# Job pacing of the gate and turn-in steps after each fast GLU column group in the S5 layer

A Trainium2 kernel in Tile, reviewed for correctness before it was run.

## The reference

~~~python
import math
import jax, jax.numpy as jnp
from jax import lax
import numpy as np
D_MODEL = 2048
BATCH = 1
SEQ = 256
DEPTH = 2
N_EVEN = (DEPTH + 1) // 2
N_ODD = DEPTH // 2
SSD_WIDTH = D_MODEL
SSD_HEAD_DIM = 64
SSD_HEADS = SSD_WIDTH // SSD_HEAD_DIM
SSD_GROUPS = 4
SSD_STATE = 128
SSD_CONV = 4
SSD_CHUNK = 256
SSD_CONV_DIM = SSD_WIDTH + 2 * SSD_GROUPS * SSD_STATE
ATT_HEADS = 16
ATT_HEAD_DIM = 128
ATT_WIDTH = ATT_HEADS * ATT_HEAD_DIM
MOBA_BLOCK = 256
MOBA_TOPK = 3
MOBA_Q_CHUNK = 64
ROPE_THETA = 500000.0
ROPE_DIM = ATT_HEAD_DIM // 4
_Z_END = SSD_WIDTH
_XBC_END = _Z_END + SSD_CONV_DIM
_DT_END = _XBC_END + SSD_HEADS
_Q_END = _DT_END + ATT_WIDTH
_K_END = _Q_END + ATT_WIDTH
_V_END = _K_END + ATT_WIDTH
IN0_WIDTH = _V_END + ATT_WIDTH
SPLITS0 = (_Z_END, _XBC_END, _DT_END, _Q_END, _K_END, _V_END)
MIX0_WIDTH = SSD_WIDTH + ATT_WIDTH
S5_WIDTH = D_MODEL
S5_GROUP = 16
S5_GROUPS = S5_WIDTH // S5_GROUP
S5_STATE = 64
S5_SCAN_CHUNK = 128
S5_C_STD = 0.5
DEEPNORM_ALPHA = (2 * DEPTH) ** 0.25
DEEPNORM_BETA = (8 * DEPTH) ** -0.25
LN_EPS = 1e-5
RMS_EPS = 1e-5
NEG_INF = -1e30
kernel_name = 'hybrid_ssd_moba_s5_deepnorm'
def layer_norm(x, g, b):
    xf = x.astype(jnp.float32)
    mu = jnp.mean(xf, axis=-1, keepdims=True)
    var = jnp.mean(jnp.square(xf - mu), axis=-1, keepdims=True)
    y = (xf - mu) * lax.rsqrt(var + LN_EPS) * g.astype(jnp.float32) + b.astype(jnp.float32)
    return y.astype(x.dtype)
def rms_norm(x, g):
    xf = x.astype(jnp.float32)
    return xf * lax.rsqrt(jnp.mean(jnp.square(xf), axis=-1, keepdims=True) + RMS_EPS) * g.astype(jnp.float32)
def causal_depthwise_conv(x, w, b):
    k = w.shape[0]
    y = lax.conv_general_dilated(x, w[:, None, :].astype(x.dtype), window_strides=(1,),
                                 padding=[(k - 1, 0)], dimension_numbers=('NWC', 'WIO', 'NWC'),
                                 feature_group_count=x.shape[-1])
    return y + b.astype(x.dtype)
def segsum(a):
    t = a.shape[-1]
    cs = jnp.cumsum(a, axis=-1)
    diff = cs[..., :, None] - cs[..., None, :]
    return jnp.where(jnp.tril(jnp.ones((t, t), dtype=bool)), diff, -jnp.inf)
def ssd_chunked_scan(x, a, b, c):
    bsz, s, h, p = x.shape
    g, n = b.shape[-2:]
    r = h // g
    pad = (-s) % SSD_CHUNK
    x = jnp.pad(x, ((0, 0), (0, pad), (0, 0), (0, 0)))
    a = jnp.pad(a, ((0, 0), (0, pad), (0, 0)))
    b = jnp.pad(b, ((0, 0), (0, pad), (0, 0), (0, 0)))
    c = jnp.pad(c, ((0, 0), (0, pad), (0, 0), (0, 0)))
    nc, l = (s + pad) // SSD_CHUNK, SSD_CHUNK
    x = x.reshape(bsz, nc, l, g, r, p)
    a = a.reshape(bsz, nc, l, g, r).transpose(0, 3, 4, 1, 2)
    b = b.reshape(bsz, nc, l, g, n)
    c = c.reshape(bsz, nc, l, g, n)
    a_cum = jnp.cumsum(a, axis=-1)
    decay = jnp.exp(segsum(a))
    cb = jnp.einsum('bclgn,bcsgn->bcgls', c, b)
    y_diag = jnp.einsum('bcgls,bgrcls,bcsgrp->bclgrp', cb, decay, x)
    decay_to_end = jnp.exp(a_cum[..., -1:] - a_cum)
    states = jnp.einsum('bclgn,bgrcl,bclgrp->bcgrpn', b, decay_to_end, x)
    states = jnp.concatenate([jnp.zeros_like(states[:, :1]), states], axis=1)
    chunk_decay = jnp.exp(segsum(jnp.pad(a_cum[..., -1], ((0, 0), (0, 0), (0, 0), (1, 0)))))
    states = jnp.einsum('bgrzc,bcgrpn->bzgrpn', chunk_decay, states)[:, :-1]
    y_off = jnp.einsum('bclgn,bcgrpn,bgrcl->bclgrp', c, states, jnp.exp(a_cum))
    y = (y_diag + y_off).reshape(bsz, nc * l, h, p)
    return y[:, :s]
def apply_partial_rotary(x, pos):
    half = ROPE_DIM // 2
    inv_freq = ROPE_THETA ** (-(jnp.arange(half, dtype=jnp.float32) * 2.0 / ROPE_DIM))
    ang = pos.astype(jnp.float32)[:, None] * inv_freq[None, :]
    cos = jnp.cos(ang)[None, :, None, :]
    sin = jnp.sin(ang)[None, :, None, :]
    xr = x[..., :ROPE_DIM].astype(jnp.float32)
    x1, x2 = xr[..., :half], xr[..., half:]
    rot = jnp.concatenate([x1 * cos - x2 * sin, x1 * sin + x2 * cos], axis=-1)
    return jnp.concatenate([rot.astype(x.dtype), x[..., ROPE_DIM:]], axis=-1)
def moba_attention(q, k, v):
    bsz, s, h, dh = q.shape
    s_pad = -(-s // MOBA_BLOCK) * MOBA_BLOCK
    padw = ((0, 0), (0, s_pad - s), (0, 0), (0, 0))
    q, k, v = jnp.pad(q, padw), jnp.pad(k, padw), jnp.pad(v, padw)
    nb = s_pad // MOBA_BLOCK
    n_sel = min(MOBA_TOPK, nb - 1)
    scale = dh ** -0.5
    kb = k.reshape(bsz, nb, MOBA_BLOCK, h, dh).transpose(0, 3, 1, 2, 4)
    vb = v.reshape(bsz, nb, MOBA_BLOCK, h, dh).transpose(0, 3, 1, 2, 4)
    k_mean = jnp.mean(kb.astype(jnp.float32), axis=3)
    b_ix = jnp.arange(bsz)[:, None, None]
    h_ix = jnp.arange(h)[None, None, :]
    blk_ids = jnp.arange(nb)
    def query_chunk(ci):
        start = ci * MOBA_Q_CHUNK
        blk = start // MOBA_BLOCK
        qc = lax.dynamic_slice_in_dim(q, start, MOBA_Q_CHUNK, axis=1).astype(jnp.float32)
        qpos = start + jnp.arange(MOBA_Q_CHUNK)
        blk_start = blk * MOBA_BLOCK
        k_own = lax.dynamic_slice_in_dim(k, blk_start, MOBA_BLOCK, axis=1).astype(jnp.float32)
        v_own = lax.dynamic_slice_in_dim(v, blk_start, MOBA_BLOCK, axis=1).astype(jnp.float32)
        kpos = blk_start + jnp.arange(MOBA_BLOCK)
        s_own = jnp.einsum('bqhd,bkhd->bqhk', qc, k_own) * scale
        causal = (kpos[None, :] <= qpos[:, None])[None, :, None, :]
        s_own = jnp.where(causal, s_own, NEG_INF)
        if n_sel == 0:
            p = jax.nn.softmax(s_own, axis=-1)
            return jnp.einsum('bqhk,bkhd->bqhd', p, v_own).astype(q.dtype)
        gate = jnp.einsum('bqhd,bhnd->bqhn', qc, k_mean)
        gate = jnp.where((blk_ids < blk)[None, None, None, :], gate, NEG_INF)
        _, top_i = lax.top_k(gate, n_sel)
        valid = jnp.arange(n_sel) < blk
        scores = []
        for r in range(n_sel):
            k_r = kb[b_ix, h_ix, top_i[..., r]].astype(jnp.float32)
            s_r = jnp.einsum('bqhd,bqhkd->bqhk', qc, k_r) * scale
            scores.append(jnp.where(valid[r], s_r, NEG_INF))
        scores.append(s_own)
        p = jax.nn.softmax(jnp.concatenate(scores, axis=-1), axis=-1)
        out = jnp.einsum('bqhk,bkhd->bqhd', p[..., n_sel * MOBA_BLOCK:], v_own)
        for r in range(n_sel):
            v_r = vb[b_ix, h_ix, top_i[..., r]].astype(jnp.float32)
            out = out + jnp.einsum('bqhk,bqhkd->bqhd', p[..., r * MOBA_BLOCK:(r + 1) * MOBA_BLOCK], v_r)
        return out.astype(q.dtype)
    out = lax.map(query_chunk, jnp.arange(s_pad // MOBA_Q_CHUNK))
    out = out.transpose(1, 0, 2, 3, 4).reshape(bsz, s_pad, h, dh)
    return out[:, :s]
def ssd_moba_mixer(x, w_in, conv_w, conv_b, dt_bias, a_log, d_skip, norm_g, w_out):
    bsz, s, _ = x.shape
    f32 = jnp.float32
    z, xbc, dt, q, k, v, gate = jnp.split(x @ w_in, SPLITS0, axis=-1)
    xbc = jax.nn.silu(causal_depthwise_conv(xbc, conv_w, conv_b))
    xs, bm, cm = jnp.split(xbc, (SSD_WIDTH, SSD_WIDTH + SSD_GROUPS * SSD_STATE), axis=-1)
    dt = jax.nn.softplus(dt.astype(f32) + dt_bias.astype(f32))
    a = -jnp.exp(a_log.astype(f32))
    xh = xs.astype(f32).reshape(bsz, s, SSD_HEADS, SSD_HEAD_DIM)
    y = ssd_chunked_scan(xh * dt[..., None], dt * a,
                         bm.astype(f32).reshape(bsz, s, SSD_GROUPS, SSD_STATE),
                         cm.astype(f32).reshape(bsz, s, SSD_GROUPS, SSD_STATE))
    y = (y + d_skip.astype(f32)[:, None] * xh).reshape(bsz, s, SSD_WIDTH)
    y_a = rms_norm(y * jax.nn.silu(z.astype(f32)), norm_g).astype(x.dtype)
    pos = jnp.arange(s)
    q = apply_partial_rotary(q.reshape(bsz, s, ATT_HEADS, ATT_HEAD_DIM), pos)
    k = apply_partial_rotary(k.reshape(bsz, s, ATT_HEADS, ATT_HEAD_DIM), pos)
    v = v.reshape(bsz, s, ATT_HEADS, ATT_HEAD_DIM)
    y_b = moba_attention(q, k, v).reshape(bsz, s, ATT_WIDTH) * jax.nn.silu(gate)
    return jnp.concatenate([y_a, y_b], axis=-1) @ w_out
def _linear_recurrence(e1, e2):
    a1, b1 = e1
    a2, b2 = e2
    return a1 * a2, a2 * b1 + b2
def s5_ssm(u, lam_re, lam_im, log_dt, b_re, b_im, c_re, c_im, d_skip):
    bsz, s, w = u.shape
    f32 = jnp.float32
    lam = lax.complex(lam_re.astype(f32), lam_im.astype(f32))
    dt = jnp.exp(log_dt.astype(f32))[:, None]
    lam_bar = jnp.exp(lam * dt)
    b_bar = ((lam_bar - 1.0) / lam)[..., None] * lax.complex(b_re.astype(f32), b_im.astype(f32))
    c_mat = lax.complex(c_re.astype(f32), c_im.astype(f32))
    nch = s // S5_SCAN_CHUNK
    ug = u.astype(f32).reshape(bsz, nch, S5_SCAN_CHUNK, S5_GROUPS, S5_GROUP).transpose(1, 0, 2, 3, 4)
    def step(h, u_blk):
        bu = jnp.einsum('gnm,blgm->blgn', b_bar, u_blk.astype(jnp.complex64))
        bu = bu.at[:, 0].add(lam_bar * h)
        a = jnp.broadcast_to(lam_bar, bu.shape)
        _, hs = lax.associative_scan(_linear_recurrence, (a, bu), axis=1)
        y = jnp.einsum('gmn,blgn->blgm', c_mat, hs).real
        return hs[:, -1], y
    h0 = jnp.zeros((bsz, S5_GROUPS, S5_STATE), jnp.complex64)
    _, ys = lax.scan(step, h0, ug)
    y = ys.transpose(1, 0, 2, 3, 4).reshape(bsz, s, w)
    return (y + d_skip.astype(f32) * u.astype(f32)).astype(u.dtype)
def s5_mixer(x, w_in, lam_re, lam_im, log_dt, b_re, b_im, c_re, c_im, d_skip, w_glu, w_out):
    u, gate = jnp.split(x @ w_in, 2, axis=-1)
    y = jax.nn.gelu(s5_ssm(u, lam_re, lam_im, log_dt, b_re, b_im, c_re, c_im, d_skip))
    ga, gb = jnp.split(y @ w_glu, 2, axis=-1)
    y = ga * jax.nn.sigmoid(gb)
    return (y * jax.nn.silu(gate)) @ w_out
def setup_inputs(seed: int = 0) -> dict:
    key = jax.random.key(seed)
    ks = jax.random.split(key, 24)
    f32 = jnp.float32
    def nrm(k, shape, std):
        return jax.random.normal(k, shape, f32) * std
    x = nrm(ks[0], (BATCH, SEQ, D_MODEL), 1.0)
    in0_w = nrm(ks[1], (N_EVEN, D_MODEL, IN0_WIDTH), D_MODEL ** -0.5)
    conv_w = nrm(ks[2], (N_EVEN, SSD_CONV, SSD_CONV_DIM), SSD_CONV ** -0.5)
    conv_b = nrm(ks[3], (N_EVEN, SSD_CONV_DIM), 0.01)
    dt0 = jnp.exp(jax.random.uniform(ks[4], (N_EVEN, SSD_HEADS), f32, math.log(1e-3), math.log(1e-1)))
    dt_bias = dt0 + jnp.log(-jnp.expm1(-dt0))
    a_log = jnp.log(jax.random.uniform(ks[5], (N_EVEN, SSD_HEADS), f32, 1.0, 16.0))
    ssd_d = 1.0 + nrm(ks[6], (N_EVEN, SSD_HEADS), 0.1)
    ssd_norm_g = 1.0 + nrm(ks[7], (N_EVEN, SSD_WIDTH), 0.02)
    out0_w = nrm(ks[8], (N_EVEN, MIX0_WIDTH, D_MODEL), DEEPNORM_BETA * MIX0_WIDTH ** -0.5)
    in1_w = nrm(ks[9], (N_ODD, D_MODEL, 2 * S5_WIDTH), D_MODEL ** -0.5)
    s5_lam_re = -0.5 + nrm(ks[10], (N_ODD, S5_GROUPS, S5_STATE), 0.01)
    s5_lam_im = math.pi * jnp.arange(S5_STATE, dtype=f32) + nrm(ks[11], (N_ODD, S5_GROUPS, S5_STATE), 0.01)
    s5_log_dt = jax.random.uniform(ks[12], (N_ODD, S5_GROUPS), f32, math.log(1e-3), math.log(1e-1))
    s5_b_re = nrm(ks[13], (N_ODD, S5_GROUPS, S5_STATE, S5_GROUP), (2 * S5_GROUP) ** -0.5)
    s5_b_im = nrm(ks[14], (N_ODD, S5_GROUPS, S5_STATE, S5_GROUP), (2 * S5_GROUP) ** -0.5)
    s5_c_re = nrm(ks[15], (N_ODD, S5_GROUPS, S5_GROUP, S5_STATE), S5_C_STD)
    s5_c_im = nrm(ks[16], (N_ODD, S5_GROUPS, S5_GROUP, S5_STATE), S5_C_STD)
    s5_d = nrm(ks[17], (N_ODD, S5_WIDTH), 1.0)
    glu_w = nrm(ks[18], (N_ODD, S5_WIDTH, 2 * S5_WIDTH), S5_WIDTH ** -0.5)
    out1_w = nrm(ks[19], (N_ODD, S5_WIDTH, D_MODEL), DEEPNORM_BETA * S5_WIDTH ** -0.5)
    ln_g = 1.0 + nrm(ks[20], (DEPTH, D_MODEL), 0.02)
    ln_b = nrm(ks[21], (DEPTH, D_MODEL), 0.02)
    return {'x': x, 'in0_w': in0_w, 'conv_w': conv_w, 'conv_b': conv_b, 'dt_bias': dt_bias,
            'a_log': a_log, 'ssd_d': ssd_d, 'ssd_norm_g': ssd_norm_g, 'out0_w': out0_w,
            'in1_w': in1_w, 's5_lam_re': s5_lam_re, 's5_lam_im': s5_lam_im, 's5_log_dt': s5_log_dt,
            's5_b_re': s5_b_re, 's5_b_im': s5_b_im, 's5_c_re': s5_c_re, 's5_c_im': s5_c_im,
            's5_d': s5_d, 'glu_w': glu_w, 'out1_w': out1_w, 'ln_g': ln_g, 'ln_b': ln_b}
def reference(x, in0_w, conv_w, conv_b, dt_bias, a_log, ssd_d, ssd_norm_g, out0_w,
              in1_w, s5_lam_re, s5_lam_im, s5_log_dt, s5_b_re, s5_b_im, s5_c_re, s5_c_im,
              s5_d, glu_w, out1_w, ln_g, ln_b):
    for layer in range(DEPTH):
        i = layer // 2
        if layer % 2 == 0:
            h = ssd_moba_mixer(x, in0_w[i], conv_w[i], conv_b[i], dt_bias[i], a_log[i],
                               ssd_d[i], ssd_norm_g[i], out0_w[i])
        else:
            h = s5_mixer(x, in1_w[i], s5_lam_re[i], s5_lam_im[i], s5_log_dt[i], s5_b_re[i],
                         s5_b_im[i], s5_c_re[i], s5_c_im[i], s5_d[i], glu_w[i], out1_w[i])
        x = layer_norm(DEEPNORM_ALPHA * x + h, ln_g[layer], ln_b[layer])
    return x
_drawn_inputs = setup_inputs
def setup_inputs(seed=0):
    import zlib
    import numpy as np
    out = dict(_drawn_inputs(seed))
    spreads = {}
    factors = {'conv_b': 8.0,
     'ssd_d': 2.685,
     'ssd_norm_g': 8.0,
     's5_lam_re': 8.0,
     's5_b_re': 3.141,
     's5_b_im': 3.16,
     's5_c_re': 3.181,
     's5_c_im': 3.121}
    for name, (base, spread) in spreads.items():
        noise = np.random.default_rng([zlib.crc32(name.encode()), seed]).standard_normal(out[name].shape)
        drawn = base * np.exp(spread * noise) if base else spread * noise
        out[name] = __import__('jax').numpy.asarray(drawn.astype(out[name].dtype))
    for name, factor in factors.items():
        out[name] = (out[name] * factor).astype(out[name].dtype)
    return out
~~~

## The kernel before

This version deadlocked:

~~~text
DeadlockException: Deadlock detected!
Tile AB_2085_12595 (needed by I-12596, InstDMACopy from kernel.py::1489) is waiting for a slot of tag 'AB' of pool 'slot' (bufs=1); all of that tag's slots are held by AB_1603_9930.
Tile p2_2055_12413 (needed by I-12414, InstDMACopy from kernel.py::1300) is waiting for a slot of tag 'p2' of pool 'wk1' (bufs=2); all of that tag's slots are held by p2_2053_12409, p2_2054_12411.
Tile turn_1941_11878 (needed by I-11879, InstMatmult from kernel.py::398) is waiting for a slot of tag 'm10' of pool 'main' (bufs=1); all of that tag's slots are held by main_1940_11871.
Tile p1_1969_12009 (needed by I-12011, InstActivation from kernel.py::1401) is waiting for a slot of tag 'p1' of pool 'wk1' (bufs=2); all of that tag's slots are held by p1_1895_11660, p1_1897_11663.
Tile main_1982_12066 (needed by I-12067, InstMatmult from kernel.py::1391) is waiting for a slot of tag 'm00' of pool 'main' (bufs=1); all of that tag's slots are held by main_1908_11717.
Tile more_1983_12070 (needed by I-12071, InstMatmult from kernel.py::1391) is waiting for a slot of tag 'g1' of pool 'gp' (bufs=1); all of that tag's slots are held by more_1909_11721.
Tile more_1984_12074 (needed by I-12075, InstMatmult from kernel.py::1391) is waiting for a slot of tag 'g0' of pool 'gp' (bufs=1); all of that tag's slots are held by more_1910_11725.
[cut]
~~~

Parts that the change does not touch are left out, as marked.

~~~python
import math
from collections import deque
from contextlib import ExitStack
import numpy as np
import concourse.bass as bass
from concourse import mybir
F32 = mybir.dt.float32
F32R = mybir.dt.float32r
AF = mybir.ActivationFunctionType
OP = mybir.AluOpType
PSUM = bass.MemoryType.PSUM
DRAM = bass.MemoryType.DRAM
P = 128
S = 256
D = 2048
KT = D // P
UK = 2
CU = KT // UK
ALPHA = 4.0 ** 0.25
NKEEP = 6
FAST = [2, 3]
STEPS = [0, 1, 4, 2, 5, 6, 3, 7]
WARM0 = 10
FIRST = 3
EPS = 1e-5
NEG = -1e30
SCALE = 128.0 ** -0.5
MAGIC = 12582912.0
# ... lines 29 to 31 left out
PI_LIM = 3.1415925
SLOT = np.array([[8 * (q // 4) + 4 * (q % 2) + 2 * ((q // 2 % 2) ^ h) + q // 2 % 2 for q in range(64)] for h in range(2)])
DUP = np.concatenate([SLOT[:, 4 * b : 4 * b + 4].reshape(-1) for b in range(16)])
GORDER = [16 * h + p + 8 * i for h in range(8) for p in range(8) for i in range(2)]
CONST = {}
PARAM = {}
# ... lines 38 to 43 left out
NCONST = _fields(CONST, [("ident", 128), ("causal", 256), ("tril", 128), ("smask", 4),
                         ("kmask", 16), ("sgn", 2), ("rope", 256)])
NPARAM = _fields(PARAM, [("convw", 96), ("convb", 24), ("normg", 16), ("ln0g", 16), ("ln0b", 16),
# ... lines 47 to 141 left out
def trunk(tc, io, out):
    nc = tc.nc
    V, A, G, T = nc.vector, nc.scalar, nc.gpsimd, nc.tensor
# ... lines 145 to 148 left out
    with ExitStack() as top:
        enter = top.enter_context
        cst = enter(tc.tile_pool(name="cst", bufs=1))
        slot = enter(tc.tile_pool(name="slot", bufs=1))
        st = enter(tc.tile_pool(name="st", bufs=4))
        main = enter(tc.tile_pool(name="main", bufs=1, space=PSUM))
        dram = enter(tc.tile_pool(name="dram", bufs=1, space=DRAM))
        ct = cst.tile([P, NCONST], F32, name="consts")
        pt = cst.tile([P, NPARAM], F32, name="params")
# ... lines 158 to 164 left out
        def aux():
            return auxp.tile([P, 512], F32, tag="aux", name=nm("aux"))
        def big(tag, shape, dt=F32):
            return slot.tile(shape, dt, tag=tag, name=nm(tag))
# ... lines 169 to 206 left out
        def split_to(i):
            while nsplit[0] <= min(i, len(units) - 1):
# ... lines 209 to 214 left out
                raw = st.tile([P, UK, 512], F32, tag="raw", name=nm("raw"))
                if n == 0:
                    wh = st.tile([P, UK, 512], F32R, tag="wh", name=nm("wh"))
                    wl = st.tile([P, UK, 512], F32R, tag="wl", name=nm("wl"))
# ... lines 219 to 234 left out
                wh = pool.tile([P, UK, 512], F32R, tag=th, name=nm("wh"))
                wl = pool.tile([P, UK, 512], F32R, tag=tl, name=nm("wl"))
# ... lines 237 to 263 left out
        def banks():
            turnno[0] += 1
            return [main.tile([P, 512], F32, tag=f"m{turnno[0] % 2}{o}", name=nm("main")) for o in range(2)]
# ... lines 267 to 399 left out
        idle = cst.tile([P, 64], F32R, name="idle")
# ... lines 401 to 409 left out
        wb = [dram.tile([P, 1792], F32, name=f"wb{b}") for b in range(16)]
        qd = dram.tile([4, P, P], F32, name="qd")
        rho = cst.tile([P, 64], F32, name="rho")
        mr0 = cst.tile([P, 2, 4], F32, name="mr0")
        mr1 = cst.tile([P, 2, 4], F32, name="mr1")
        st0 = cst.tile([P, 2, 4, 6], F32, name="st0")
        st1 = cst.tile([P, 2, 5, 6], F32, name="st1")
        ax = enter(ExitStack())
        auxp = ax.enter_context(tc.tile_pool(name="auxp", bufs=4, space=PSUM))
        with ExitStack() as l0:
            wk = l0.enter_context(tc.tile_pool(name="wk", bufs=1))
            pp = l0.enter_context(tc.tile_pool(name="pp", bufs=1))
            def a4(shape, dt=F32):
                return wk.tile(shape, dt, tag="a4", bufs=6, name=nm("a4"))
            def b3(shape):
                return wk.tile(shape, F32, tag="b3", bufs=4, name=nm("b3"))
            def c2(shape):
                return wk.tile(shape, F32, tag="c2", bufs=3, name=nm("c2"))
# ... lines 428 to 453 left out
            def dt_mm():
                wdt = a4([P, KT, 32])
                nc.sync.dma_start(wdt, io["wdt"])
                wdp = wk.tile([P, KT, 64], F32R, tag="a4", bufs=6, name="wdp")
# ... lines 458 to 463 left out
            cumd = dram.tile([32, S], F32, name="cumd")
            dts = wk.tile([P, 2, 32], F32, name="dts")
            cums = wk.tile([P, 2, 32], F32, name="cums")
            cf0 = big("CF", [P, 2, 4096])
            def dt_jobs():
# ... lines 469 to 491 left out
                def soft4():
# ... lines 493 to 496 left out
                    ea = wk.tile([32, 1], F32, name="ea")
# ... lines 498 to 517 left out
            def conv_jobs(ps, ft, f0, acc):
                def tap(f, p):
# ... lines 520 to 527 left out
                    return go
                jobs.extend([tap(f0 + o, p) for o, p in enumerate(ps)])
            def silu_job(dst, acc):
                jobs.append(lambda: A.activation(dst, acc, AF.Silu))
# ... lines 532 to 563 left out
            lam = pp.tile([P, 2, 128, 3], F32, name="lam")
            wri = pp.tile([P, 2, 128], F32, name="wri")
            phi = pp.tile([P, 2, 64], F32, name="phi")
# ... lines 567 to 676 left out
            def block_jobs(b):
# ... lines 678 to 683 left out
                def loads():
                    bc = h["bc"] = pp.tile([P, 4, 8, 16], F32, tag="bc", name=nm("bc"))
                    nc.sync.dma_start(bc.rearrange("p a g m -> p (a g m)"), io["s5bc"][b].rearrange("p a g m -> p (a g m)"))
                    bt = h["bt"] = pp.tile([P, 2, 4, 64], F32, tag="bt", bufs=2, name=nm("bt"))
                    nc.sync.dma_start(bt.rearrange("p r a n -> p (r a n)"), io["s5bt"][b])
                    lt = h["lt"] = pp.tile([P, 4, 2, 64], F32, tag="lt", bufs=2, name=nm("lt"))
# ... lines 690 to 693 left out
                def wides():
                    bc = h["bc"]
                    bb = h["bb"] = pp.tile([P, 8, 16, 4], F32, tag="bb", bufs=2, name=nm("bb"))
                    tm = pp.tile([P, 2, 8, 16], F32, tag="tm", name=nm("tm"))
# ... lines 698 to 702 left out
                def fcs():
                    bc = h["bc"]
                    ft = h["ft"] = pp.tile([P, 8, 16, 4], F32, tag="ft", bufs=2, name=nm("ft"))
                    tm = pp.tile([P, 8, 16, 3], F32, tag="tm", name=nm("tm"))
# ... lines 707 to 712 left out
                def ets():
                    bt, lt = h["bt"], h["lt"]
                    et = pp.tile([P, 4, 2, 64], F32, tag="et", name=nm("et"))
                    te = pp.tile([P, 4, 2, 64], F32, tag="te", name=nm("te"))
# ... lines 717 to 735 left out
                def mts():
                    pk = hk["pk"].rearrange("p (a m t) -> p a m t", m=16, t=4)
                    dc = PR("s5d")[:, 4 * b - 4 : 4 * b + 4].unsqueeze(2).to_broadcast([P, 8, 16])
                    dd = pp.tile([P, 8, 16], F32, tag="tm", name=nm("dd"))
                    om = hk["om"] = pp.tile([P, 8, 16, 4], F32, tag="om", name=nm("om"))
# ... lines 741 to 755 left out
            dt_turn = dts_todo.pop()
            back.extend(dts_todo)
            back.extend([lambda: None, dt_turn, cb_job((0, 1)), cb_job((2, 3))])
            back.extend(trig_jobs() + table_jobs())
            goal[0] = unit[0] + 4 * CU
            xs = cf0[:, 0, :].rearrange("p (t n) -> p t n", t=2)
# ... lines 762 to 779 left out
            ssq = wk.tile([P, S], F32, name="ssq")
            ones = wk.tile([P, P], F32, name="ones")
            G.memset(ssq, 0.0)
            G.memset(ones, 1.0)
            def head_jobs(k):
# ... lines 785 to 818 left out
                def comb():
# ... lines 820 to 823 left out
                    for f in range(2):
                        G.tensor_tensor(ssq, ssq, jk[:, f, :], op=OP.add)
                rest = lambda: None
                return [rest, rest, decay, weigh, apply, comb] if b else [load, rest, decay, weigh]
            four = [{} for _ in range(8)]
            def skewed(lists):
# ... lines 830 to 852 left out
            for j in range(4):
# ... lines 854 to 856 left out
                if j == 0:
                    jobs.extend(held)
                    goal[0] = unit[0] + 6 * CU
                    back.extend(skewed([head_jobs(k) for k in range(16)]))
            yb = {}
            cosb = C("rope")[0:64].unsqueeze(1).to_broadcast([64, 2, S])
# ... lines 863 to 877 left out
            def attn_jobs(g, qT, kT, v, sg):
                for hp in range(2):
                    hold = {}
                    def score(i, hp=hp, hold=hold):
                        def go():
                            h = 2 * hp + i
                            if i == 0:
                                hold["sn"] = b3([P, 2, 384])
                                hold["mx"] = wk.tile([P, 4], F32, tag="mx", bufs=2, name=nm("mx"))
                                hold["sm"] = wk.tile([P, 4], F32, tag="sm", bufs=2, name=nm("sm"))
# ... lines 888 to 914 left out
                    def pv(hp=hp, hold=hold):
# ... lines 916 to 931 left out
                        V.tensor_tensor(ybl[:, f : f + 2, :], sv, ybh[:, f : f + 2, :].bitcast(F32), op=OP.subtract)
                    jobs.extend([score(0), score(1), turn, pv])
            for g in range(4):
                qT = a4([P, 4, S])
# ... lines 936 to 939 left out
                v = a4([P, 2, 512])
                jobs.extend([lambda ps=ps, v=v, t=t: A.activation(v[:, t, :], ps[t], AF.Copy) for t in range(2)])
                if g == 0:
                    finish()
                    back.append(rms_job)
                    back.extend([scale_job(2 * f) for f in range(8)])
                    for b in range(16):
                        back.extend(block_jobs(b) + [phasor_job(b)])
                    goal[0] = unit[0] + 13 * CU + 6 * CU
                sg = a4([P, 4, S])
# ... lines 950 to 995 left out
        with ExitStack() as lt:
            tp = lt.enter_context(tc.tile_pool(name="tp", bufs=1))
            keep[0], keep[1] = tp, range(unit[0] + 2 * CU - NKEEP, unit[0] + 2 * CU)
            jobs.append(lambda ps=ps: res0(tp.tile([P, 2, 512], F32, tag="xr", name="xr2"), ps, 2, (0, 1)))
# ... lines 1000 to 1013 left out
            def shifted(t, f0, engine=A):
                px = tail[t, f0]
                vt = tail[t, f0] = tp.tile([P, 4, P], F32, tag="vt", bufs=2, name=nm("vt"))
# ... lines 1017 to 1028 left out
            def sums(ps, t):
                xr = tp.tile([P, 2, 512], F32, tag="xr", name=nm("xr"))
# ... lines 1031 to 1108 left out
        with ExitStack() as l1:
            wk = l1.enter_context(tc.tile_pool(name="wk1", bufs=2))
            scan = l1.enter_context(ExitStack())
            scanps = l1.enter_context(ExitStack())
            ws = scan.enter_context(tc.tile_pool(name="ws", bufs=2))
            sp = scanps.enter_context(tc.tile_pool(name="sp", bufs=1, space=PSUM))
            turnps = [lambda j: sp.tile([P, 2, 512], F32, tag=("dec", "enc")[j % 2], name=nm("turn"))[:, 0, :]]
            def w1(tag, shape, bufs=2, dt=F32):
                pool = ws if tag in ("ut", "um", "wt", "rt", "ys") else wk
                return pool.tile(shape, dt, tag=tag, bufs=bufs, name=nm(tag))
            ud = [dram.tile([32, 64, 64], F32, name=f"ud{j}") for j in range(4)]
            yd = [dram.tile([32, 64, 64], F32, name=f"yd{j}") for j in range(4)]
# ... lines 1121 to 1123 left out
            def u_first(ps):
                def go():
                    px = sp.tile([P, 2, 512], F32, tag="enc", name=nm("turn"))
# ... lines 1127 to 1161 left out
            def ssm(b):
# ... lines 1163 to 1175 left out
                def enc():
                    px = d["x"] = sp.tile([P, 2, 512], F32, tag="enc", name=nm("enc"))
# ... lines 1178 to 1208 left out
                def dec():
                    wt, u, gt = d["w"], um[b // 2], d["g"]
                    py = d["y"] = sp.tile([P, 2, 512], F32, tag="dec", name=nm("dec"))
# ... lines 1212 to 1264 left out
            sg1 = wk.tile([P, 2, D], F32, tag="sg1", bufs=1, name="sg1")
            for j in range(8):
                if j == 0:
                    jobs.append(u_first(first1))
                elif j < 4:
                    def half(ps, i, j=j):
                        ut = w1("ut", [P, 2, S])
                        u_sum(ps, ut)
                        u_store(ut, j, i)
                    for i in range(2):
                        ps = product_pairs(x1pair)
                        jobs.append(lambda ps=ps, i=i, f=half: f(ps, i))
                else:
                    ps = product("x", x1hl)
                    jobs.append(lambda ps=ps, j=j: [A.activation(sg1[:, t, 512 * j - 2048 : 512 * j - 1536], ps[t], AF.Silu) for t in range(2)])
                if j == 0:
                    back.extend([lambda fs=fs: [f() for f in fs] for t, fs in sorted(steps.items())])
                    goal[0] = unit[0] + 7*CU+10
            def y5hl(k):
                return (y5["h"], y5["l"]), k
            y2 = big("CF", [P, 2, KT, S], F32R)
            y2h, y2l = y2[:, 0], y2[:, 1]
            def turned_in(f0, rows):
                px = turnps[0](f0 // 2)
                with tc.issue_after(lastmm[0].ins):
                    transpose4(px, [rows[o][:, f * P : f * P + P] for f in range(2) for o in range(2)])
                pv = px.rearrange("p (f s c) -> p f s c", f=4, s=4)
                ho, lo = (y[:, f0 : f0 + 2, :].rearrange("p f (t c s) -> p (f t) s c", t=2, s=4) for y in (y2h, y2l))
                A.activation(ho, pv, AF.Copy)
                V.tensor_tensor(lo, pv, ho.bitcast(F32), op=OP.subtract)
            rest = lambda: None
            def residual(j, row):
                sl = slice(512 * j, 512 * j + 512)
                def part(r, op):
                    t = row()
                    nc.gpsimd.dma_start(t, lnrow(r)[:, sl])
                    xv = x1[:, :, sl]
                    return lambda: V.tensor_tensor(xv, xv, t.unsqueeze(1).to_broadcast([P, 2, 512]), op=op)
                return [part(0, OP.mult), part(1, OP.add)]
            def row1():
                return w1("p2", [P, 2, 256]).rearrange("p a n -> p (a n)")
            def glu_jobs(ps, j):
                d = {}
                def gate():
                    sb = w1("gt", [P, 2, 256])
                    t1 = d["t"] = w1("p1", [P, 2, 256])
                    for t in range(2):
                        A.activation(sb[:, t, :], ps[t][:, 256:512], AF.Sigmoid)
                    for t in range(2):
                        V.tensor_tensor(t1[:, t, :], ps[t][:, 0:256], sb[:, t, :], op=OP.mult)
                    V.tensor_tensor(t1, t1, sg1[:, :, 256 * j : 256 * j + 256], op=OP.mult)
                jobs.extend([gate, rest, rest, lambda: turned_in(2 * j, [d["t"][:, o, :] for o in range(2)])])
            def y2hl(k):
                return (y2h, y2l), k
            NF = len(FAST)
            more = {}
            def scanned():
                finish()
                scan.close()
                scanps.close()
                more["p"] = l1.enter_context(tc.tile_pool(name="gp", bufs=1, space=PSUM))
                set0 = more["s"] = 1 - turnno[0] % 2
                turnps[0] = lambda j: main.tile([P, 512], F32, tag=f"m{1 - set0}{1 - j % 2}" if j else f"m{set0}1", name=nm("turn"))
                more["f"] = l1.enter_context(tc.tile_pool(name="fa", bufs=1)).tile([P, 2, NF, 2, 2, P], F32R, name="forms")
                more["x"] = l1.enter_context(tc.tile_pool(name="fx", bufs=1))
                jobs.extend(form_jobs())
            def form_jobs():
                n = NF * 2 * S
                h = {}
                def whole():
                    h["x"] = more["x"].tile([P, NF, 2, 2, P], F32, name="fsum")
                    xv, hv, lv = (m.rearrange("p i f t n -> p (i f t n)") if m is h["x"] else
                                  m[:, 2 * FAST[0] : 2 * FAST[0] + 2 * NF, :].rearrange("p k n -> p (k n)") for m in (h["x"], y5["h"], y5["l"]))
                    V.tensor_tensor(xv, hv.bitcast(F32), lv.bitcast(F32), op=OP.add)
                def sums():
                    x = h["x"]
                    a11, a12, a21, a22 = x[:, :, 0, 0], x[:, :, 1, 0], x[:, :, 0, 1], x[:, :, 1, 1]
                    V.tensor_tensor(a22, a21, a22, op=OP.add)
                    V.tensor_tensor(a21, a11, a21, op=OP.subtract)
                    V.tensor_tensor(a11, a22, a11, op=OP.subtract)
                    V.tensor_tensor(a12, a12, a11, op=OP.subtract)
                def parts():
                    xv, hv, lv = (m.rearrange("p i f t n -> p (i f t n)") for m in (h["x"], more["f"][:, 0], more["f"][:, 1]))
                    A.activation(hv, xv, AF.Copy)
                    V.tensor_tensor(lv, xv, hv.bitcast(F32), op=OP.subtract)
                return [whole, sums, parts]
            product_pair(y5hl, scanned, glu_jobs)
            forms, fx, gp, set0 = more["f"], more["x"], more["p"], more["s"]
            def fast_unit(raws, second):
                def go(n):
                    raw = st.tile([P, UK, 512], F32, tag="raw", name=nm("raw"))
                    lastraw[0] = nc.sync.dma_start(raw.rearrange("p k n -> p (k n)"), units[n])
                    if not second:
                        wh, wl = (st.tile([P, UK, 512], F32R, tag=t, name=nm(t)) for t in ("wh", "wl"))
                        raws[0] = raw
                        split(n, raw, wh, wl)
                        return
                    wh, wl = (fx.tile([P, 1, 512], F32R, tag=t, bufs=2, name=nm(t)) for t in ("bh", "bl"))
                    ra = raws[0]
                    ta, tb = (fx.tile([P, 2, 512], F32, tag="mix", bufs=2, name=nm("mix")) for _ in range(2))
                    V.tensor_tensor(ta, ra, raw[:, 1:2, :].to_broadcast([P, 2, 512]), op=OP.subtract)
                    V.tensor_tensor(tb[:, 0, :], ta[:, 1, :], ra[:, 0, :], op=OP.add)
                    V.tensor_tensor(tb[:, 1, :], raw[:, 0, :], tb[:, 0, :], op=OP.subtract)
                    got = [(wh, wl)]
                    A.activation(wh[:, 0, :], raw[:, 0, :], AF.Copy)
                    V.tensor_tensor(wl[:, 0, :], raw[:, 0, :], wh[:, 0, :].bitcast(F32), op=OP.subtract)
                    for t, pool, bufs in ((ta, fx, 2), (tb, st, 4)):
                        th, tl = (pool.tile([P, UK, 512], F32R, tag=tag, bufs=bufs, name=nm(tag)) for tag in ("wh", "wl"))
                        high = A.activation(th, t, AF.Copy)
                        low = V.tensor_tensor(tl, t, th.bitcast(F32), op=OP.subtract)
                        got.append((th, tl))
                    splits[n] = (high, low)
                    ready[n] = got
                    nsplit[0] += 1
                return go
            tags = {"x": f"m{set0}0", "1": f"m{set0}1", "5": "g3", "6": f"m{1 - set0}0", "7": f"m{1 - set0}1", "2": "g0", "3": "g1", "4": "g2"}
            def glu_group(g, extra=()):
                ps, extra = {}, deque(extra)
                kinds = [k in FAST for k in STEPS]
                f1 = max(i for i in range(CU) if kinds[i])
                def mm(name, x, w, last):
                    start = name not in ps
                    if start:
                        ps[name] = (main if tags[name][0] == "m" else gp).tile([P, 512], F32, tag=tags[name], name=nm("main" if tags[name][0] == "m" else "more"))
                    (xh, xl), (wh, wl) = x, w
                    for i, (l, r) in enumerate(((xh, wh), (xh, wl), (xl, wh))):
                        lastmm[0] = T.matmul(ps[name], l, r, start=start and i == 0, stop=last and i == 2, skip_group_check=True)
                def act(k, t):
                    return [y5[n][:, k, t * P : t * P + P] for n in "hl"]
                def sub(w, j):
                    return [m[:, j, :] for m in w]
                t = {}
                def tile(tag):
                    return w1(tag, [P, 2, 256]).rearrange("p a n -> p (a n)")
                def middle():
                    t["1"], t["3"] = tile("p1"), tile("gt")
                    A.activation(t["1"], ps["1"], AF.Copy)
                    t["2"] = tile("p1")
                def middle1():
                    V.tensor_tensor(t["2"], ps["6"], t["1"], op=OP.add)
                    V.tensor_tensor(t["3"], t["2"], ps["5"], op=OP.subtract)
                def middle2():
                    t["4"] = tile("gt")
                    V.tensor_tensor(t["2"], t["2"], ps["7"], op=OP.add)
                    V.tensor_tensor(t["4"], t["2"], ps["5"], op=OP.subtract)
                def end():
                    V.tensor_tensor(t["4"], ps["x"], t["4"], op=OP.add)
                    A.activation(t["4"], t["4"], AF.Sigmoid)
                    V.tensor_tensor(t["3"], ps["3"], t["3"], op=OP.add)
                    A.activation(t["3"], t["3"], AF.Sigmoid)
                    V.tensor_tensor(t["1"], ps["2"], t["1"], op=OP.add)
                    V.tensor_tensor(t["2"], ps["4"], t["2"], op=OP.add)
                def gate(o):
                    def go():
                        y, s = t["12"[o]], t["34"[o]]
                        V.tensor_tensor(s, s, sg1[:, o, 512 * g : 512 * g + 512], op=OP.mult)
                        V.tensor_tensor(y, y, s, op=OP.mult)
                    return go
                def half(i):
                    return lambda: turned_in(4 * g + 2 * i, [t["12"[o]][:, 256 * i : 256 * i + 256] for o in range(2)])
                def plain(i, x, unit_parts):
                    for name, k, w in unit_parts:
                        mm(name, x[k, int(name in "4x")], w, i == CU - 1 and count[name] == 1)
                        count[name] += 1
                def used(i, k):
                    unit[0] += 1
                    if extra:
                        run(extra.popleft())
                    pump(2 * (CU - 1 - i) + 1 - k)
                for i, (pair, fast) in enumerate(zip(STEPS, kinds)):
                    split_to(unit[0] + 3)
                    x = {(k, o): act(2 * pair + k, o) for k in range(2) for o in range(2)}
                    count = dict.fromkeys("x324", 0)
                    if fast:
                        a, (b, ta, tb) = ready.pop(unit[0]), ready.pop(unit[0] + 1)
                        n = FAST.index(pair)
                        s = {(k, o): [forms[:, m, n, k, o, :] for m in range(2)] for k in range(2) for o in range(2)}
                        parts = [("1", x[0, 0], sub(a, 0)), ("3", s[1, 0], sub(a, 1)), ("2", x[1, 0], sub(b, 0)),
                                 ("5", s[1, 1], sub(ta, 0)), ("7", s[0, 1], sub(ta, 1)),
                                 ("6", s[0, 0], sub(tb, 0)), ("4", x[1, 1], sub(tb, 1))]
                        for name, xv, w in sorted(parts, key=lambda p: "1357264".index(p[0])):
                            mm(name, xv, w, i == f1 and name in "1567")
                        used(i, 0)
                        split_to(unit[0] + 3)
                    else:
                        a = ready.pop(unit[0])
                        pa = [(name, int(name in "3x"), sub(a, int(name in "3x"))) for name in "x324"]
                        if i < CU - 1:
                            plain(i, x, pa)
                            used(i, 0)
                            split_to(unit[0] + 3)
                            b = ready.pop(unit[0])
                        else:
                            b = ready.pop(unit[0] + 1)
                        pb = [(name, 1 - int(name in "3x"), sub(b, int(name in "3x"))) for name in "x324"]
                        if i < CU - 1:
                            plain(i, x, pb)
                        else:
                            plain(i, x, [p for two in zip(pa, pb) for p in two])
                            used(i, 0)
                            split_to(unit[0] + 3)
                    if i == f1:
                        middle()
                        run(middle1)
                        run(middle2)
                    used(i, 1)
                end()
                jobs.extend([gate(0), rest, gate(1), rest, half(0), rest, half(1)])
            base = unit[0]
            for g in (1, 2, 3):
                for i, pair in enumerate(STEPS):
                    raws = [None]
                    for k in range(2):
                        if pair in FAST:
                            special[base + 16 * g - 16 + 2 * i + k] = fast_unit(raws, k)
            for g in (1, 2, 3):
                glu_group(g)
            jobs.extend(residual(0, row1) + residual(1, row1))
            first2 = product("x", y2hl)
        with ExitStack() as l2:
            tp = l2.enter_context(tc.tile_pool(name="tp2", bufs=1))
            tpp = l2.enter_context(tc.tile_pool(name="tpp", bufs=1, space=PSUM))
            keep[0], keep[1] = tp, range(unit[0] + 2 * CU, unit[0] + 3 * CU)
            gb1 = big("AB", [P, 2, D])
            nc.gpsimd.dma_start(gb1[:, 0, :], lnrow(2))
            nc.gpsimd.dma_start(gb1[:, 1, :], lnrow(3))
            def res1(ps, j, t):
                dst = x1[:, t, 512 * j : 512 * j + 512]
                V.scalar_tensor_tensor(dst, dst, ALPHA, ps[t], op0=OP.mult, op1=OP.add)
                V.bn_stats(st1[:, t, j, :], dst)
            for j in range(3):
                if j == 1:
                    for i in (2, 3):
                        jobs.extend(residual(i, lambda: tp.tile([P, 512], F32, tag="row", bufs=2, name=nm("row"))))
                ps = product("x", y2hl, prelude=lambda u: split_to(unit[0] + 3 + u) if j == 2 else None) if j else first2
                for t in range(2):
                    jobs.append(lambda ps=ps, j=j, t=t: res1(ps, j, t))
            def whole(t):
                mr = mr1[:, t]
                def first():
                    res1(ps_t[t], 3, t)
                    norm_stats(st1[:, :, 0:4, :], mr1, t)()
                    V.scalar_tensor_tensor(mr[:, 3:4], mr[:, 0:1], -1.0, mr[:, 2:3], op0=OP.mult, op1=OP.mult)
                def piece(i):
                    def go():
                        sl = slice(576 * i, min(576 * i + 576, D))
                        xv = x1[:, t, sl]
                        if i == 3:
                            A.activation(xv, xv, AF.Identity, bias=mr[:, 3:4], scale=mr[:, 2:3])
                            G.tensor_tensor(xv, xv, gb1[:, 0, sl], op=OP.mult)
                            G.tensor_tensor(xv, xv, gb1[:, 1, sl], op=OP.add)
                        else:
                            V.scalar_tensor_tensor(xv, xv, mr[:, 0:1], gb1[:, 0, sl], op0=OP.subtract, op1=OP.mult)
                            V.scalar_tensor_tensor(xv, xv, mr[:, 2:3], gb1[:, 1, sl], op0=OP.mult, op1=OP.add)
                        (nc.sync if i % 2 else nc.scalar).dma_start(out[t * P : t * P + P, sl], xv)
                    return go
                return [first] + [piece(i) for i in (3, 0, 1, 2)]
            NB = 360
            NV = (640, 304, 384)
            xg = tp.tile([P, 2, NB], F32, name="xg")
            gn = tp.tile([P, 2, NB], F32, name="gn")
            def scaled_row(i):
                def go():
                    sl = slice(NB * i, NB * i + NB)
                    A.activation(gn[:, i, :], gb1[:, 0, sl], AF.Copy, scale=-1.0)
                    V.tensor_tensor(xg[:, i, :], x1[:, 1, sl], gb1[:, 0, sl], op=OP.mult)
                return go
            def last():
                t = 1
                mr = mr1[:, t]
                chain = []
                def then(f, *args, **kw):
                    with ExitStack() as pin:
                        if chain:
                            pin.enter_context(tc.issue_after(chain[-1].ins))
                        chain.append(f(*args, **kw))
                pf = [tpp.tile([P, 512], F32, name=f"tail{i}")[:, 0:NB] for i in range(2)]
                for i in range(2):
                    T.matmul(pf[i], ident, xg[:, i, :], start=True, stop=False)
                low, high = x1[:, t, 1536 : 1536 + S], x1[:, t, 1536 + S :]
                then(V.scalar_tensor_tensor, x1[:, t, 1536:], x1[:, t, 1536:], ALPHA, ps_t[t][t], op0=OP.mult, op1=OP.add)
                then(V.bn_stats, st1[:, t, 3, :], low)
                then(V.tensor_tensor, high, high, ps_t[t][2][:, S:], op=OP.add)
                then(V.bn_stats, st1[:, t, 4, :], high)
                then(V.bn_aggr, mr[:, 0:2], st1[:, t, :, :].rearrange("p a b -> p (a b)"))
                then(V.tensor_scalar, mr[:, 2:3], mr[:, 1:2], EPS, None, op0=OP.add)
                dg = tp.tile([P, 2, P], F32, name="dg")
                first = A.activation(dg[:, 0, :], ident, AF.Copy, scale=mr[:, 0:1])
                with tc.issue_after(first.ins):
                    root = A.activation(mr[:, 3:4], mr[:, 2:3], AF.Sqrt)
                with tc.issue_after(root.ins):
                    A.activation(dg[:, 1, :], ident, AF.Copy, scale=mr[:, 3:4])
                sls = [slice(2 * NB + sum(NV[:i]), 2 * NB + sum(NV[: i + 1])) for i in range(len(NV))]
                def centre(i):
                    xv = x1[:, t, sls[i]]
                    then(V.scalar_tensor_tensor, xv, xv, mr[:, 0:1], gb1[:, 0, sls[i]], op0=OP.subtract, op1=OP.mult)
                def rescale(i):
                    xv = x1[:, t, sls[i]]
                    then(V.scalar_tensor_tensor, xv, xv, mr[:, 2:3], gb1[:, 1, sls[i]], op0=OP.mult, op1=OP.add)
                    nc.sync.dma_start(out[t * P : t * P + P, sls[i]], xv)
                centre(0)
                then(V.reciprocal, mr[:, 2:3], mr[:, 3:4])
                for i in range(2):
                    T.matmul(pf[i], dg[:, 0, :], gn[:, i, :], start=False, stop=False)
                for i in range(2):
                    T.matmul(pf[i], dg[:, 1, :], gb1[:, 1, NB * i : NB * i + NB], start=False, stop=True)
                rescale(0)
                for i in range(1, len(NV)):
                    centre(i)
                    rescale(i)
                for i in range(2):
                    sl = slice(NB * i, NB * i + NB)
                    A.activation(x1[:, t, sl], pf[i], AF.Copy, scale=mr[:, 2:3])
                    nc.scalar.dma_start(out[t * P : t * P + P, sl], x1[:, t, sl])
            ps_t = {}
            def after1(ps, t):
                ps_t[t] = ps
                if t == 0:
                    jobs.extend(whole(0) + [scaled_row(0), scaled_row(1)])
                else:
                    jobs.append(last)
            product_apart(y2hl, CU, CU, after1, spare=lambda: tpp.tile([P, 512], F32, name="part"))
            drain()
def kernel(**inputs):
    import concourse.bacc as _bacc
    import concourse.tile as _tile
    from concourse.bass_utils import run_bass_kernel_spmd as _run
    nc = _bacc.Bacc("TRN2", target_bir_lowering=False, num_devices=1)
    arrays, io = {}, {}
    for name, a in _layout(inputs).items():
        arrays[f"in_{name}"] = np.ascontiguousarray(a)
        io[name] = nc.dram_tensor(f"in_{name}", a.shape, mybir.dt.from_np(a.dtype), kind="ExternalInput").ap()
    out = nc.dram_tensor("out_x", (S, D), F32, kind="ExternalOutput").ap()
    with _tile.TileContext(nc, schedule_with_timeline_sim=True) as tc:
        trunk(tc, io, out)
    r = _run(nc, [arrays], core_ids=[0])
    return r.results[0]["out_x"].reshape(1, S, D)
~~~

## The change

Each GLU group of 512 outputs leaves four result tiles that must be gated, transposed in two halves and written as high and low parts into `y2`. This work is queued as jobs that run between the weight units of the next group. The change drops two of the three idle `rest` jobs. Both gates and both transposes then run in the plain steps at the start of the next group, before its fast products take the PSUM banks that the transposes borrow.

~~~diff
--- before.py
+++ after.py
@@ -1468,9 +1468,9 @@
                         run(middle1)
                         run(middle2)
                     used(i, 1)
                 end()
-                jobs.extend([gate(0), rest, gate(1), rest, half(0), rest, half(1)])
+                jobs.extend([gate(0), gate(1), half(0), rest, half(1)])
             base = unit[0]
             for g in (1, 2, 3):
                 for i, pair in enumerate(STEPS):
                     raws = [None]
~~~

## The check

The check is the build for the chip, then a run in the instruction-level simulator with its race detector on. The run must end, and the outputs must be finite and agree with the reference within bounds. The ways it can end:

A. it passes
B. a data race: two accesses to the same memory (SBUF, PSUM or DRAM) that nothing orders, a PSUM bank conflict among them
C. a semaphore race: a wait that different increments can meet, or an increment or clear that is not ordered with a wait and can change what the wait sees
D. deadlock or hang: instructions wait on each other for ever, whether the build finds the cycle, the simulator stops, or the run times out
E. NaN or inf turns up in an output or on the way
F. wrong values: finite, but they differ from the reference by more than the check allows
G. a read of memory that was never written or still holds another tile's data, or an access out of bounds
H. the build refuses the kernel: no space, an operand or instruction that the hardware rules do not allow, or a check of the builder such as low-precision accumulation
I. the chip stops the program with an error

## The review, before the run

**The old cycle.** With `x` in `m00`, the reported tags give `set0 = 0`, so "6" is `m10` and "7" is `m11`. `half(i)` calls `turnps[0](2g+i)`, so `half(0)` borrows `m11` and `half(1)` borrows `m10`.

The report has `turn_1941` waiting for `m10`, held by `main_1940`. `main_1940` is group 2's "6", and `turn_1941` is `half(1)` of group 1. "6" is freed only by `middle1`, which needs both `p1` slots. Those are `p1_1895` and `p1_1897`, the `t["1"]` and `t["2"]` of group 1, which `half(1)` still has to read. That closes the loop.

**Pump pace, worked out from ids.** `pump` is not shown. "6" is allocated at 11871. Three matmuls for "6" and three for "4" fill 11872 to 11877, and the turn follows at 11878. So `half(1)`, the seventh job, ran in `used(3, 0)`, the seventh call.

Tile ids agree. After "4" (1911) come 24 split tiles (3+3+3+9+3+3), one turn and "1", "5", "7", which puts "6" at 1940. The pace is one job per unit.

**New order.**
- `gate(0)` runs at (0,0), `gate(1)` at (0,1), `half(0)` at (1,0), `rest` at (1,1) and `half(1)` at (2,0).
- The first fast step is i = 3, because `STEPS[3]` is 2.
- `m11` goes old "7", turn, new "7". `m10` goes old "6", turn, new "6".
- The old holders end in `middle2` and `middle1` of the earlier group, before its `end()`. One unit of slack remains: `half(1)` may still slip to (2,1).

**Other slots.**
- `p1` (2): both halves read both tiles and precede the next `middle`. Safe.
- `gt` (2): freed by the two gates. Safe.
- `x`, "2", "3", "4": read by `end()`, which waits on no turn of its own group. Safe.
- `issue_after(lastmm[0].ins)`: at (1,0) and (2,0) this names plain matmuls. They need only splits and banks already freed by the previous `end()`. No back edge.
- `st`, `mix`, `bh`, `bl`: unchanged, and group 1 got through both fast pairs with them.

**After group 3.** Nine jobs (five plus four residuals) spread over the eight units of `first2`. `half(0)` writes k tiles 12 and 13 and `half(1)` writes 14 and 15. Even at one job per unit they run after the third and fifth units, before the units that read them.

`set0 = 1 - turnno[0] % 2` makes the next `banks()` use `m00`/`m01`, provided no `banks()` call follows `scanned`. The borrowed `m10`/`m11` are then not taken by that product. The third residual row waits for the first residual job, which waits on nothing later. `AB` waits only for the last readers of `y5`. Every shown wait follows from the one cycle.

**Values.** `rest` does nothing, and `gate(0)` and `gate(1)` touch different tiles. The fast form also checks out.
- The activation forms are S1 = A21+A22, S3 = A11−A21, S2 = S1−A11 and S4 = A12−S2.
- `ta` is (B11−B12, B22−B12). `tb` is (B11−B12+B22, B21−`tb[0]`).
- Subtracting "5" supplies the sign. The four results in `end()` are C11, C12, C21 and C22, and the gates pair t1 with t3 and t2 with t4.
- `start` falls on each accumulator's first matmul. `stop` falls at `f1` for "1567" and at the last step for "x324".

**Space and races.** Four `main` banks plus four `gp` banks make the eight that the Trainium skill's "PSUM — Partial Sum Buffer" page gives. Each accumulator has its own bank, so no `start` clears another group's bits. No tile size changes. Ordering on `y2`, `x1` and the banks comes from the declared tile accesses, and the changed jobs add no raw semaphore.

**Least trusted place.** The hidden bodies of `pump`, `product` and `product_pair`: another slot cycle after group 3, or an unseen mismatch between weight layout and `STEPS`. The earlier build never reached a numeric comparison, so the values rest on reading alone.

Chances: A 0.80, B 0.01, C 0.01, D 0.09, E 0.01, F 0.04, G 0.02, H 0.02, I 0.00.

Forecast: A

## The result

The version passed the check. It also gave the right result on a Trainium2 chip.

## Why

**What decides it.** The earlier build and this one differ in one line, the list of jobs queued at the end of `glu_group`. The earlier build deadlocked and this one passed. The cause therefore lies in when those jobs run, since no tile size, bank or operand changed.

**The cycle that was there.** The report has `x` waiting on `m00`, so `set0` is 0. `tags` then gives "6" the bank `m10` and "7" the bank `m11`. `half(i)` calls `turnps[0](2g + i)`, so `half(1)` takes `m10`.

The holder comes first in code order. `main_1940` is allocated at 11871. Three matmuls of "6" and three of "4" fill 11872 to 11877, and `turn_1941` follows at 11878. The turn waits for `main_1940`.

The `p1` holders have ids 11660 and 11663. The gap fits `middle`: a `p1`, a `gt`, an activation, a `p1`. The waiting `p1_1969` has the same pattern at 12009 to 12011. A third group's `x`, `main_1982`, follows it, so these are groups 1, 2 and 3.

`main_1940` is freed by `V.tensor_tensor(t["2"], ps["6"], t["1"], op=OP.add)`. That needs `p1_1969`, which waits for one of the two `p1` slots that group 1's tiles hold. Those are last read by `half(1)` of group 1, which is `turn_1941` itself.

**What orders it now.** The old `half(1)` was the seventh job, and its turn stands after the first fast matmuls, where the seventh `used` call pumps. This fits one job per call. At that pace the five-job list puts `half(0)` at (1,0) and `half(1)` at (2,0).

`STEPS[3]` is the first pair in `FAST`, so "7" and "6" are first written at i = 3. Each borrowed bank now passes in code order from the old accumulator to the turn, and then to the new accumulator. The old accumulators are released by `middle1` and `middle2`, which precede `end()` and the turns.

**The neighbouring slots.** Both halves of a group read both `p1` tiles and, as before the change, come before the next `middle` in code order. The `gt` tiles are freed by the two gates. `with tc.issue_after(lastmm[0].ins):` now pins both transposes of groups 1 and 2 behind plain matmuls, at that pace, whose accumulators reuse banks that the previous `end()` frees.

After group 3, the halves write k tiles 12 to 15. At one job per unit they run after the third and fifth units of `first2`, ahead of the seventh and eighth, which read those tiles if `product`, whose body is left out, walks k in order.

**What would break it.** At that pace, if a fast pair stood at index 2 of `STEPS`, "6" would start before the pump of (2,0), and `half(1)` would again be queued behind it. By the same count, putting back one `rest` before `half(1)` moves it to (2,1), the last safe place, and two restore the cycle. Only the version with both put back was run; the others were not run.

**Numbers.** The list change alters no arithmetic. Within the check's bounds, the pass confirms the fast product, which the earlier build never took to a comparison.

**Not settled.** The body of `pump` is left out above, so the pace rests on one fitted position. Whether dropping a single `rest` would do was not run. The report is cut, so the remaining waits are read as consequences of the cycle. No times are given.

## On a chip

A simulator pass alone leaves open real timing and rounding on the engines. PSUM collisions, which the Trainium skill's "PSUM — Partial Sum Buffer" page describes as a hardware error and wrong data when two engines touch one bank and quadrant at once, are among the races the check looks for. Here the version also gave the right result on a Trainium2 chip, so for that run the correctness of the result is settled. How far repeated runs or other inputs would agree rests on nothing shown.

## The review in hindsight

The review forecast A and was right. The deciding step was reading the pace from the report: "So `half(1)`, the seventh job, ran in `used(3, 0)`, the seventh call". From that it placed the new `half(1)` at (2,0), before the first fast step at i = 3. It also closed the cycle by name, through `m10`, `middle1` and the two `p1` slots.

One step is firmer in wording than in proof. "The pace is one job per unit" comes from a single position; an uneven pump could also put the seventh job in the seventh call. The review covered part of this by noting that one unit of slack remains, and it named `pump` among the least trusted places. "Every shown wait follows from the one cycle" was likewise stated without tracing each chain, though the pass is consistent with it.

## What to carry to other kernels

When a job borrows a bank or slot by tag, place it in code order against both the previous and the next user of that tag. If the next user is first written before the borrower, the tag has no other slot, and that user's release needs something the borrower still has to free, the build deadlocks. An empty pacing job ahead of a borrower can move it along that order, so adding or removing one can change the slot order too. Tile and instruction numbers in a deadlock report can suggest the pace of a job queue whose body cannot be read.
